# A change to a kernel

A Trainium2 kernel in raw Bass. Each change is traced through the code before it is run; then its result is given, and at the end why.

## The inputs

From the reference program:

~~~python
D_MODEL = 1024
BATCH = 1
SEQ = 512
DEPTH = 1
MIX_WIDTH = D_MODEL
CONV_WIDTH = MIX_WIDTH // 2
CONV_GROUPS = 8
CONV_K = 3
MLSTM_HEADS = 4
MLSTM_V_DIM = (MIX_WIDTH - CONV_WIDTH) // MLSTM_HEADS
MLSTM_QK_DIM = MLSTM_V_DIM // 2
CHUNK = 128
D_FF = 2816
FFN_RESIDUAL_SCALE = 0.5
EPS = 1e-6
NEG_INF = -1e30
IN_SIZES = (CONV_WIDTH, CONV_WIDTH, CONV_WIDTH,
            MLSTM_HEADS * MLSTM_QK_DIM, MLSTM_HEADS * MLSTM_QK_DIM,
            MLSTM_HEADS * MLSTM_V_DIM, MLSTM_HEADS * MLSTM_V_DIM,
            2 * MLSTM_HEADS, 2 * MLSTM_HEADS)
W_IN_COLS = sum(IN_SIZES)
N_HEADS = 16
HEAD_DIM = D_MODEL // N_HEADS
D_ATTN = N_HEADS * HEAD_DIM
BLOCK_Q = 128
SB_SCALE = HEAD_DIM ** -0.5
POOL_WINDOWS = (2, 4, 8, 16)
N_POOL_GROUPS = len(POOL_WINDOWS)
D_POOL = D_MODEL
POOL_GROUP_DIM = D_POOL // N_POOL_GROUPS
SPLITS = (D_ATTN, D_ATTN, D_ATTN, D_ATTN, D_POOL, D_POOL, D_MODEL, D_MODEL)
IN_COLS = sum(SPLITS)
_drawn_inputs = setup_inputs
def setup_inputs(seed=0):
    out = dict(first_inputs(seed))
    for name, value in second_inputs(seed + 1).items():
        if name != "x":
            out[name + "_2"] = value
    return out
def setup_inputs(seed=0):
    import zlib
    import numpy as np
    out = dict(_drawn_inputs(seed))
    spreads = {}
    factors = {'conv_b': 4.475,
     'gate_i_bias': 8.0,
     'mlstm_norm': 3.189,
     'norm_ffn2_post': 3.614,
     'norm_gain_2': 8.0,
     'b_ada_2': 8.0,
     'pool_scale_2': 8.0}
    for name, (base, spread) in spreads.items():
        noise = np.random.default_rng([zlib.crc32(name.encode()), seed]).standard_normal(out[name].shape)
        drawn = base * np.exp(spread * noise) if base else spread * noise
        out[name] = __import__('jax').numpy.asarray(drawn.astype(out[name].dtype))
    for name, factor in factors.items():
        out[name] = (out[name] * factor).astype(out[name].dtype)
    return out
~~~

## The kernel

This version passes the check below. Parts that the changes do not touch are left out, as marked.

~~~python
import concourse.bass as bass
from concourse import mybir
from contextlib import ExitStack
fp32 = mybir.dt.float32
f32r = mybir.dt.float32r
bf16 = mybir.dt.bfloat16
ALU = mybir.AluOpType
ACT = mybir.ActivationFunctionType
AX = mybir.AxisListType
P = 128
T = 512
TB = T // P
D = 1024
KD = D // P
FF = 2816
KF = FF // P
SLOT = 2048
CB = SLOT // KD
EPS = 1e-6
NEG = -1e30
ORDER = [7, 6, 4, 0, 1, 2, 3, 5]
HEADS = 4
DK = 64
DV = 128
CONV = 512
QO, KO, VO, OO, GO = 3 * CONV, 3 * CONV + 256, 3 * CONV + 512, 3 * CONV + 1024, 3 * CONV + 1536
PAIRS = 8
WINDOWS = (2, 4, 8, 16)
ZSCALE = 0.125
NFI = 2 * FF // CB
NFO = KF // 2
S_F1I = 0
S_F1O = S_F1I + NFI
S_MIX = S_F1O + NFO
S_MO = S_MIX + 12
S_F2I = S_MO + 4
S_F2O = S_F2I + NFI
S_ATT = S_F2O + NFO
S_POOL = S_ATT + 2 * PAIRS
S_FIN = S_POOL + 9
S_OUT = S_FIN + 16
S_END = S_OUT + 4
POOL_ORDER = [("u", 0), ("u", 1), ("z", 0), ("u", 2), ("z", 1), ("u", 3), ("z", 2), ("z", 3)]
MIXER = [(0, "qk", {0: [("gates",), ("ada", 0)], 1: [("ada", 1)], 2: [("ada", 2)], 3: [("ada", 3)], 4: [("ada", 4), ("sums",)],
# ... lines 45 to 66 left out
WORK = {}
# ... lines 68 to 72 left out
MIX_OUT = (0, 2, 3, 1)
MIX_READ = {entry[:2]: n + 1 for n, entry in enumerate(MIXER)}
ATT_PE = {0: [("Q", 0, 0)], 1: [("PV", 1), ("Q", 0, 1)], 2: [("V",), ("Q", 0, 2)], 4: [("T", 0, 0), ("Q", 0, 3)],
          5: [("T", 0, 1)], 6: [("Q", 1, 0)], 7: [("T", 0, 2), ("Q", 1, 1)], 8: [("T", 0, 3)], 9: [("Q", 1, 2)],
          10: [("PV", 0), ("T", 1, 0)], 11: [("Q", 1, 3)], 12: [("T", 1, 1)], 13: [("T", 1, 2)], 15: [("T", 1, 3)]}
ATT_ACT = {0: [("Q", 0, 0), ("v2",)], 1: [("Q", 0, 1), ("hi", 0)], 2: [("sum", 1), ("Q", 0, 2)], 3: [("V",), ("sz",), ("gah",)],
# ... lines 79 to 81 left out
ATT_DVE = {0: [("Q", 0, 0)], 1: [("Q", 0, 1)], 2: [("sum", 1), ("Q", 0, 2)], 3: [("V",), ("gate",), ("zs",)],
# ... lines 83 to 85 left out
ATT_LATE = ("PV", 1), ("sum", 1), ("gate",), ("gah",), ("gal",)
class Chain:
    def __init__(self, engine, sem):
        self.engine, self.sem, self.base, self.n, self.i, self.per = engine, sem, 0, 0, None, 0
    def enter(self, i, per, start=0):
        self.base, self.n, self.i, self.per = self.base + self.n - start * per, 0, i, per
    def leave(self, end):
        assert self.n == self.per, self.n
        self.base, self.n, self.i = self.base + end * self.per, 0, None
    def link(self, instruction):
        self.n += 1
        at = self.base + self.n
        if self.i is not None:
            at = self.i * self.per + at
        instruction.then_inc(self.sem, 1)
        self.engine.wait_ge(self.sem, at)
def program(nc, a, out):
    with ExitStack() as ctx:
        keep = ctx
        def sb(name, shape, dt=fp32, where=None):
            return (where or keep).enter_context(nc.sbuf_tensor(name, shape, dt))
        def sem(name):
            return ctx.enter_context(nc.semaphore(name))
# ... lines 109 to 138 left out
        h7 = sb("h7", [P, T])
        with ExitStack() as phase:
            hid = sb("hid", [P, KF, T], where=phase)
            sg = sb("sg", [P, 2, T], where=phase)
# ... lines 143 to 146 left out
            ada = sb("ada", [P, 3 * D], where=phase)
        with ExitStack() as phase:
            xtok = sb("xtok", [P, TB, D], where=phase)
        with ExitStack() as phase:
            outS = sb("outS", [P, TB, D], where=phase)
        with ExitStack() as phase:
            with ExitStack() as inner:
                gh = sb("gh", [P, KD, P], f32r, where=inner)
                gl = sb("gl", [P, KD, P], f32r, where=inner)
            with ExitStack() as inner:
                yh = sb("yh", [P, 2, 2, T], f32r, where=inner)
                yl = sb("yl", [P, 2, 2, T], f32r, where=inner)
            E = sb("E", [P, 2, TB, T], where=phase)
            Sx = sb("Sx", [P, TB, T], where=phase)
            Mb = sb("Mb", [P, 4, T], where=phase)
            mrow = sb("mrow", [64, T], where=phase)
            erow = sb("erow", [64, T], where=phase)
            vT = sb("vT", [P, 2, T], where=phase)
            vS = sb("vS", [P, 2, TB, P + 1], where=phase)
            qS = sb("qS", [P, T], where=phase)
            kS = sb("kS", [P, T], where=phase)
            ql = sb("ql", [P, T], f32r, where=phase)
            cgS = sb("cgS", [P, 2, T], where=phase)
            ux = sb("ux", [P, 2, T + 2], where=phase)
            ct = sb("ct", [P, 2, T], where=phase)
            sgo = sb("sgo", [P, HEADS, T], where=phase)
            hs = sb("hs", [P, 2, T], where=phase)
            yA = sb("yA", [P, 4, T], where=phase)
            with ExitStack() as inner:
                k2m = sb("k2m", [P, 2, T], f32r, where=inner)
                q2m = sb("q2m", [P, 2, T], f32r, where=inner)
            yB = sb("yB", [P, 4, T], where=phase)
        dt_, dg = h7, acc[:].rearrange("p (b t) -> p b t", t=P)
        y_unit = yA[:, 0:2, :], yB[:, 0:2, :], yA[:, 2:4, :], yB[:, 2:4, :]
        rsq = sq[:, 0, :]
        zrow, lrow = E[:, 0, 0, :], E[:, 0, 1, :]
        frow, brow, crow = E[0:64, 0, 2, :], E[0:64, 0, 3, :], E[0:64, 1, 0, :]
        with ExitStack() as phase:
            gah = sb("gah", [P, KD, T], f32r, where=phase)
            gal = sb("gal", [P, KD, T], f32r, where=phase)
            with ExitStack() as inner:
                wTh = sb("wTh", [P, TB, T], f32r, where=inner)
                wTl = sb("wTl", [P, TB, T], f32r, where=inner)
                Gc = sb("Gc", [P, P * TB * (TB + 1) // 2 + TB], where=inner)
                Wt = sb("Wt", [P, P * TB * (TB + 1) // 2], where=inner)
                vph = sb("vph", [P, 2, TB, P], f32r, where=inner)
                vp = sb("vp", [P, 2, TB, P], f32r, where=inner)
                zs = sb("zs", [P, T], where=inner)
                ga = sb("ga", [P, T], where=inner)
                be = sb("be", [P, 2, T], where=inner)
                g1 = sb("g1", [P, 2, T], where=inner)
                q2 = sb("q2", [P, 2, T], f32r, where=inner)
                k2 = sb("k2", [P, 2, T], f32r, where=inner)
                kl = sb("kl", [P, 2, T], f32r, where=inner)
# ... lines 201 to 211 left out
        ps = ctx.enter_context(nc.psum_tensor("ps", [P, 8, T], fp32))
# ... lines 213 to 215 left out
        slot_used = sem("slot_used")
# ... lines 217 to 220 left out
        x_ready = sem("x_ready")
# ... lines 222 to 227 left out
        t_done, ah_done, a_ready = sem("t_done"), sem("ah_done"), sem("a_ready")
# ... lines 229 to 234 left out
        edges = sem("edges")
        z_done, abs_done, ln_done, rows_done, erow_done = sem("z_done"), sem("abs_done"), sem("ln_done"), sem("rows_done"), sem("erow_done")
        wk_mm, wk_free = sem("wk_mm"), sem("wk_free")
# ... lines 238 to 259 left out
        def pcol(name, k):
            return par[:, col[name] + k:col[name] + k + 1]
        def load_vectors(engine, names, loaded):
            for name, rows in names:
                at = col[name]
                engine.dma_start(par_rows[at:at + rows, :], flat(a[name]).rearrange("(r p) -> r p", p=P)).then_inc(loaded, 16)
        def flat(ap):
            n = len(ap.shape)
            letters = " ".join("abc"[:n])
            return ap if n == 1 else ap.rearrange(f"{letters} -> ({letters})")
        def wview(name):
            w = a[name]
            w = w.rearrange("o r c -> (o r) c") if len(w.shape) == 3 else w
            return w.rearrange("(k p) c -> p k c", p=P)
        W1I, W1O = wview("w_ffn1_in"), wview("w_ffn1_out")
        W2I, W2O = wview("w_ffn2_in"), wview("w_ffn2_out")
        WMI, WMO = wview("w_mix_in"), wview("w_mix_out")
        WHI, WHO = wview("w_in_2"), wview("w_out_2")
        WBA, WBB = wview("w_branch_a_2"), wview("w_branch_b_2")
        WAD = wview("w_ada_2")
        PWV = a["pool_w_2"].rearrange("o g (k p) c -> p (o g k) c", p=P)
        evacuated = {slot: (pf_done, n) for slot, n in MIX_READ.items()}
        R_F1, R_MO, R_F2, R_OUT = 0, NFO, NFO + 4, 2 * NFO + 4
        def whole(o, last, j):
            return (bank_done, 7 * o + j + 1) if j < 7 else (slot_used, last + 1)
        X_DVE = 5
        FIRST, OTHER = slice(SLOT // 2, SLOT), slice(0, SLOT // 2)
        XB = {0: 0, 1: X_DVE, 2: X_DVE + 8, 3: X_DVE + 16, 4: X_DVE + 20}
        ACC = {stage: 6 * stage - 3 * (stage > 6) for stage in range(8)}
        T_OF = {1: 0, 3: 1, 5: 2, 6: 3, 7: 4}
        OUT_ORDER = ORDER[1:] + ORDER[:1]
        OUT_ACT, OUT_DVE = [4, 1, 7], [2, 3, 5, 0, 6]
        def span(direction, b):
            return (b * P, T) if direction == 0 else (0, (b + 1) * P)
        def gc_at(i):
            return i * (i + 1) // 2 * P + i
        def wt_of(i):
            return Wt[:, i * (i + 1) // 2 * P:(i + 1) * (i + 2) // 2 * P]
        HALF = slice(0, DK), slice(DK, 2 * DK)
        def sq6(j):
            return hid[:, j, :]
# ... lines 301 to 306 left out
            def load(n, source):
                w = raw[n % 2][:, :].rearrange("p (k c) -> p k c", k=source.shape[1])
                sp.dma_start(w, source).then_inc(raw_full[n % 2], 16)
            def load_two(n, left, right):
                w = raw[n % 2][:, :].rearrange("p (k c) -> p k c", k=KD)
                sp.dma_start(w[:, :, 0:P], left).then_inc(raw_full[n % 2], 16)
                sp.dma_start(w[:, :, P:2 * P], right).then_inc(raw_full[n % 2], 16)
# ... lines 314 to 384 left out
        def _(pool):
# ... lines 386 to 411 left out
            def add_squares(stage):
                for j in range(1, 7):
                    pool.wait_ge(sq_done, 8 * stage + j + 1)
                    if j == 1 and stage:
                        pool.wait_ge(sum_done, stage)
                    if j > 1:
                        pool.wait_ge(acc_step, ACC[stage] + j - 1)
                    nc.gpsimd.tensor_tensor(acc[:], sq[:, 0, :] if j == 1 else acc[:], sq[:, j % 2, :], ALU.add).then_inc(acc_step, 1)
            def add_residual(stage, x_stage):
                for j, k in list(enumerate(ORDER))[1:]:
                    pool.wait_ge(t_done, 8 * T_OF[stage] + j + 1)
                    nc.gpsimd.tensor_tensor(xT[:, k, :], tt[:, j % 2, :], xT[:, k, :], ALU.add).then_inc(x_ready, 1)
            add_squares(0)
            pool.wait_ge(sc_done, 1)
            with pool.Fori(0, 3 * KD) as j:
                chain.enter(j, 3)
                pool.dma_start(ada_raw[:, :, :], WAD[:, :, bass.ds(j * P, P)]).then_inc(ada_in, 16)
                pool.wait_ge(ada_in, j * 16 + 16)
                chain.link(nc.gpsimd.tensor_tensor(ada_raw[:, :, :], ada_raw[:, :, :],
                                                   sc[:, :].unsqueeze(2).to_broadcast([P, KD, P]), ALU.mult))
                chain.link(nc.gpsimd.tensor_tensor(ada_raw[:, 0:4, :], ada_raw[:, 0:4, :], ada_raw[:, 4:8, :], ALU.add))
                chain.link(nc.gpsimd.tensor_tensor(ada_raw[:, 0:2, :], ada_raw[:, 0:2, :], ada_raw[:, 2:4, :], ALU.add))
                nc.gpsimd.tensor_tensor(ada[:, bass.ds(j * P, P)], ada_raw[:, 0, :], ada_raw[:, 1, :],
                                        ALU.add).then_inc(ada_step, 1)
                pool.wait_ge(ada_step, j + 1)
            chain.leave(3 * KD)
            pool.wait_ge(rlo_done, 2)
            nc.gpsimd.memset(gh[:].bitcast(fp32), 0.0)
            nc.gpsimd.memset(gl[:].bitcast(fp32), 0.0).then_inc(gpad, 1)
            add_residual(1, 1)
            pool.wait_ge(slot_used, S_MIX)
            nc.gpsimd.memset(vS[:, :, :, P:P + 1], 1.0)
            nc.gpsimd.memset(ux[:, :, 0:1], 0.0)
            nc.gpsimd.memset(ux[:, :, T + 1:T + 2], 0.0).then_inc(edges, 1)
            add_squares(2)
            add_residual(3, 2)
            pool.wait_ge(slot_used, S_ATT)
            nc.gpsimd.memset(vph[:].bitcast(fp32), 0.0)
            nc.gpsimd.memset(kl[:].bitcast(fp32), 0.0)
            for i in range(TB):
                last = nc.gpsimd.memset(Gc[:, gc_at(i + 1) - 1:gc_at(i + 1)], 1.0)
            last.then_inc(att_init, 1)
            for j in range(1, KD, 2):
                k = ORDER[j]
                pool.wait_ge(t_done, 8 * T_OF[5] + j + 1)
                nc.gpsimd.tensor_tensor(xT[:, k, :], tt[:, j % 2, :], xT[:, k, :], ALU.add).then_inc(x_odd, 1)
            add_squares(7)
        @block.scalar
        def _(act):
            chain = Chain(act, act_self)
            load_vectors(act, vectors[:9], par_in)
            def hi(n, i=0):
                step = landed[n] - landed[n - 2] if n >= 2 else 16
                act.wait_ge(raw_full[n % 2], i * step + landed[n])
                if n >= 2:
                    act.wait_ge(slot_used, i * 2 + (n - 1))
                nc.scalar.activation(wh[n % 2][:], raw[n % 2][:], ACT.Copy).then_inc(hi_done, 1)
            def squares(stage, ready, banks=False):
                for j, k in enumerate(ORDER):
                    ready(j, k)
# ... lines 472 to 481 left out
            def root(stage):
                act.wait_ge(var_done, stage + 1)
                nc.scalar.activation(r4[:], r4[:], ACT.Sqrt).then_inc(rstd_done, 1)
            def load_root(n):
                nc.scalar.activation(scrap[:, n:n + 1], zero1[:], ACT.Sqrt)
            def pre_norm(stage, pre, x_stage, shift=False):
                squares(stage, lambda j, k: act.wait_ge(*((x_ready, XB[x_stage] + j // 2 + 1) if j % 2 == 0 else (x_odd, j // 2 + 1))))
                root(stage)
                for j, k in enumerate(ORDER):
                    act.wait_ge(t_done, 8 * T_OF[stage] + j + 1)
                    if shift:
                        nc.scalar.activation(ah[:, k, :], tt[:, j % 2, :], ACT.Identity, bias=mod[:, k:k + 1]).then_inc(ah_done, 1)
                    else:
                        nc.scalar.activation(ah[:, k, :], tt[:, j % 2, :], ACT.Copy).then_inc(ah_done, 1)
            def scaled_hi(pre, x_stage, gain, between=None):
                for j, k in enumerate(ORDER):
                    if between and j == 3:
                        between()
                    act.wait_ge(x_ready, XB[x_stage] + (j + 1 if x_stage else min(j + 1, X_DVE)))
                    nc.scalar.activation(ah[:, k, :], xT[:, k, :], ACT.Copy, scale=pcol(gain, k)).then_inc(ah_done, 1)
            def post_norm(stage, o, last):
                load_root(o)
                def ready(j, k):
                    if k == 7:
                        act.wait_ge(h7_done, o + 1)
                    else:
                        act.wait_ge(*whole(o, last, j))
                squares(stage, ready, banks=True)
                root(stage)
            def ffn(f, stage, base_in, base_out):
                def unit(j, i=0):
                    act.wait_ge(hid_ready, i * 2 + (f * NFO + j + 1))
                    if j >= 2:
                        act.wait_ge(slot_used, i * 2 + (base_out + j - 1))
                    nc.scalar.activation(rh[:, j % 2, :, :], hid[:, bass.ds(i * 4 + 2 * j, 2), :], ACT.Copy).then_inc(rhi_done, 1)
                def pair(i, units=()):
                    hi(base_in + 2, i)
                    if isinstance(i, int) and i == 0:
                        root(stage)
                    for j in units:
                        unit(j)
                    act.wait_ge(gt_done, i + (f * NFO + 1))
                    nc.scalar.activation(sg[:], gt[:], ACT.Silu).then_inc(silu_done, 1)
                    hi(base_in + 3, i)
# ... lines 526 to 545 left out
            def other_half():
                act.wait_ge(raw_full[0], landed[0])
                nc.scalar.activation(wh[0][:, OTHER], raw[0][:, OTHER], ACT.Copy).then_inc(hi_done, 1)
# ... lines 549 to 564 left out
            def from_work(step, target, view=None):
                act.wait_ge(wk_mm, WORK[step])
                source = ps[:, 4 + WORK[step] % 2, :]
                nc.scalar.activation(target, source if view is None else view(source), ACT.Copy).then_inc(wk_free, 1)
            def mixer_step(kind, *step):
                if kind == "spread":
# ... lines 571 to 652 left out
            def att_step(step, r):
# ... lines 654 to 671 left out
                elif kind == "sum":
                    act.wait_ge(pv_mm, r * 2 + 1 if h == 0 else r * 2)
                    nc.scalar.activation(pvl[HALF[h], :], ps[HALF[1 - h], 7, :], ACT.Copy).then_inc(pv_low, 1)
                elif kind == "T":
                    i = step[2]
# ... lines 677 to 703 left out
            def read_k(i):
                act.wait_ge(slot_used, i * 2 + (S_ATT + 1))
                act.wait_ge(q_mm, i * 8)
                for e in range(2):
                    last = nc.scalar.activation(k2[HALF[e], e, :], ps[HALF[e], 1, :], ACT.Copy)
                last.then_inc(qe_done, 1)
            def read_q(i):
                act.wait_ge(q_mm, i * 8)
                for e in range(2):
                    last = nc.scalar.activation(q2[HALF[e], e, :], ps[HALF[e], 0, :], ACT.Copy, scale=ZSCALE)
                last.then_inc(qe_done, 1)
            def read_k_other(i):
                act.wait_ge(qe_done, i * 3 + 1)
                for e in range(2):
                    last = nc.scalar.activation(k2[HALF[1 - e], e, :], k2[HALF[e], e, :].bitcast(fp32), ACT.Copy)
                last.then_inc(qe_done, 1)
            def att_round(r):
                ends = isinstance(r, int) and r in (0, PAIRS - 1)
                for s in range(16):
                    for step in ATT_ACT.get(s, []):
                        if ends and r == 0 and step in ATT_LATE:
                            continue
                        if ends and r == PAIRS - 1 and step[0] in ("k own", "q own", "k other"):
                            continue
                        att_step(step, r)
# ... lines 729 to 748 left out
            def pool_hi(g):
                act.wait_ge(d_done, g + 1)
                source = p1 if g in (1, 3) else p2
                nc.scalar.activation(dh[:, 2 * g:2 * g + 2, :], source[:], ACT.Copy).then_inc(dhi_done, 1)
# ... lines 753 to 772 left out
            def out_hi(j):
                act.wait_ge(mg_done, j + 1)
                nc.scalar.activation(ah[:, 2 * j:2 * j + 2, :], mg[:, 2 * j:2 * j + 2, :], ACT.Copy).then_inc(rhi_done, 1)
# ... lines 776 to 811 left out
        def _(dve):
            chain = Chain(dve, dve_self)
            def lo(n, i=0):
                dve.wait_ge(hi_done, i * 2 + (n + 1))
                nc.vector.tensor_tensor(wl[n % 2][:], raw[n % 2][:], wh[n % 2][:].bitcast(fp32), ALU.subtract).then_inc(lo_done, 1)
            def variance(stage, bank, spread=True):
                dve.wait_ge(sum_done, stage + 1)
                chain.link(nc.vector.tensor_scalar(r4[:], ps[:, bank, 0:TB], 1.0 / D, EPS, ALU.mult, ALU.add))
                nc.vector.reciprocal(r4[:], r4[:]).then_inc(var_done, 1)
                dve.wait_ge(*((rb_done if spread else rstd_done), stage + 1))
            def pre_norm(stage, pre, gain, shift=False):
                variance(stage, 4)
                def scaled(j):
                    if j >= 2:
                        dve.wait_ge(a_ready, 8 * pre + j - 1)
                    k = ORDER[j]
                    nc.vector.scalar_tensor_tensor(tt[:, j % 2, :], xT[:, k, :], gain(k), ps[:, 4, :], ALU.mult, ALU.mult).then_inc(t_done, 1)
                scaled(0)
                for j, k in enumerate(ORDER):
# ... lines 831 to 833 left out
                    if shift:
                        nc.vector.scalar_tensor_tensor(al[:, k, :], tt[:, j % 2, :], mod[:, k:k + 1], ah[:, k, :].bitcast(fp32),
                                                       ALU.add, ALU.subtract).then_inc(a_ready, 1)
                    else:
                        nc.vector.tensor_tensor(al[:, k, :], tt[:, j % 2, :], ah[:, k, :].bitcast(fp32), ALU.subtract).then_inc(a_ready, 1)
            def scaled_lo(j, pre, gain):
                k = ORDER[j]
                dve.wait_ge(ah_done, 8 * pre + j + 1)
                nc.vector.scalar_tensor_tensor(al[:, k, :], xT[:, k, :], pcol(gain, k), ah[:, k, :].bitcast(fp32),
                                               ALU.mult, ALU.subtract).then_inc(a_ready, 1)
            def add_squares(stage):
                for j in range(1, 7):
                    dve.wait_ge(sq_done, 8 * stage + j + 1)
                    dve.wait_ge(*((sum_done, stage) if j == 1 else (acc_step, ACC[stage] + j - 1)))
                    nc.vector.tensor_tensor(acc[:], sq[:, 0, :] if j == 1 else acc[:], sq[:, j % 2, :], ALU.add).then_inc(acc_step, 1)
# ... lines 849 to 853 left out
                def scaled(j):
                    if j >= 2:
                        if after:
                            dve.wait_ge(x_ready, XB[x_stage] + j - 1)
                        else:
                            dve.wait_ge(*((x_ready, XB[x_stage] + j // 2) if j % 2 == 0 else (x_odd, j // 2)))
                    k = ORDER[j]
                    dve.wait_ge(*whole(o, last, j))
                    nc.vector.scalar_tensor_tensor(tt[:, j % 2, :], ps[:, k, :] if j else h7[:], pcol(gain, k), rstd[:] if j else ps[:, 7, :],
                                                   ALU.mult, ALU.mult).then_inc(t_done, 1)
                def added(j):
                    k = ORDER[j]
                    dve.wait_ge(t_done, 8 * T_OF[stage] + j + 1)
                    nc.vector.tensor_tensor(xT[:, k, :], tt[:, j % 2, :], xT[:, k, :], ALU.add).then_inc(x_ready, 1)
# ... lines 868 to 885 left out
            def ffn(f, stage, base_in, base_out):
                r2 = rstd[:].unsqueeze(1).to_broadcast([P, 2, T])
                def unit(j, i=0):
                    dve.wait_ge(rhi_done, i * 2 + ((R_F1, R_F2)[f] + j + 1))
                    nc.vector.tensor_tensor(rl[:, j % 2, :, :], hid[:, bass.ds(i * 4 + 2 * j, 2), :],
                                            rh[:, j % 2, :, :].bitcast(fp32), ALU.subtract).then_inc(rlo_done, 1)
                def pair(i, units=()):
                    lo(base_in + 2, i)
# ... lines 894 to 932 left out
            for half, ready, done, chunks in ((FIRST, hi_first, lo_first, range(3)), (OTHER, hi_done, lo_done, range(3, KD))):
                dve.wait_ge(ready, 1)
                nc.vector.tensor_tensor(wl[0][:, half], raw[0][:, half], wh[0][:, half].bitcast(fp32), ALU.subtract).then_inc(done, 1)
                for j in chunks:
                    scaled_lo(j, 0, "norm_ffn1_pre")
# ... lines 938 to 947 left out
            def mixer_step(kind, *step):
# ... lines 949 to 975 left out
                elif kind == "prep":
                    p, h, d = step
                    u = 4 * p + 2 * h + d
                    dve.wait_ge(wk_free, WORK["bc", p, 2 * h + d])
                    dve.wait_ge(E_done, u)
                    mask = (maskF, maskB)[d]
                    nc.vector.scalar_tensor_tensor(dg, Mb[:, 2 * h + d, :].rearrange("p (b t) -> p b t", t=P), -1.0,
                                                   mask[:].unsqueeze(1).to_broadcast([P, TB, P]), ALU.mult, ALU.add).then_inc(dg_done, 1)
                elif kind == "weigh":
                    p, h, d = step
                    u = 4 * p + 2 * h + d
                    dve.wait_ge(E_done, u + 1)
                    dve.wait_ge(wk_free, WORK["S", p, h, TB - 1])
                    for b in range(TB):
                        t0, t1 = span(d, b)
# ... lines 991 to 1011 left out
                    mean = h4[:, 2 * p + h, :]
                    chain.link(nc.vector.tensor_tensor(dt_[:], hs[:, h, :], hs[:, h, :], ALU.mult))
                    chain.link(nc.vector.tensor_reduce(mean, dt_[:].rearrange("p (b d) -> p b d", d=DV), AX.X, ALU.add))
                    chain.link(nc.vector.tensor_scalar(mean, mean, 1.0 / DV, EPS, ALU.mult, ALU.add))
                    nc.vector.reciprocal(mean, mean).then_inc(hr_done, 1)
                elif kind == "hx":
                    p, h = step
                    head = 2 * p + h
                    dve.wait_ge(hsr_done, head + 1)
                    target = hs[:, h, :].rearrange("p (b d) -> p b d", d=DV)
                    nc.vector.tensor_tensor(target, target, h4[:, head, :].unsqueeze(2).to_broadcast([P, TB, DV]), ALU.mult).then_inc(hn_done, 1)
                elif kind == "hz":
                    p, h = step
                    head = 2 * p + h
                    dve.wait_ge(wk_free, WORK["hy", p, h])
                    dve.wait_ge(so_done, p + 1)
                    nc.vector.scalar_tensor_tensor((yA, yB)[p][:, 2 + h, :], tt[:, h, :], pcol("mlstm_norm", head), sgo[:, head, :],
                                                   ALU.mult, ALU.mult).then_inc(y_done, 1)
                elif kind == "conv":
                    p = step[0]
                    dve.wait_ge(*evacuated[p, "hc"])
                    for tap in (1, 0, 2):
                        for c in range(2):
                            w = pcol("conv_w", 4 * tap + 2 * p + c)
                            if tap == 1:
                                last = nc.vector.tensor_scalar(ct[:, c, :], ux[:, c, 1:T + 1], w, pcol("conv_b", 2 * p + c), ALU.mult, ALU.add)
                            else:
                                last = nc.vector.scalar_tensor_tensor(ct[:, c, :], ux[:, c, tap:tap + T], w, ct[:, c, :], ALU.mult, ALU.add)
                        chain.link(last)
                    chain.link(nc.vector.tensor_tensor(ct[:], ct[:], rstd[:].unsqueeze(1).to_broadcast([P, 2, T]), ALU.mult))
                elif kind == "split":
                    unit = MIX_OUT[step[0]]
                    dve.wait_ge(rhi_done, R_MO + step[0] + 1)
                    nc.vector.tensor_tensor(yl[:, step[0], :, :], y_unit[unit], yh[:, step[0], :, :].bitcast(fp32),
                                            ALU.subtract).then_inc(rlo_done, 1)
            for n, (p, what, during) in enumerate(MIXER):
                b = 2 * (n % 2)
                for k in range(KD):
                    if k == 3 and n and MIXER[n - 1][1] != "qk":
                        lo(S_MIX + n + 1)
                    for step in during.get(k, ()):
                        mixer_step(*step)
                dve.wait_ge(slot_used, S_MIX + n + 1)
                sums, r2 = ps[:, b:b + 2, :], rstd[:].unsqueeze(1).to_broadcast([P, 2, T])
                if what == "qk":
                    if p:
                        dve.wait_ge(wk_free, WORK["S", 0, 1, TB - 1])
                    nc.vector.tensor_tensor(kS[:], ps[:, b + 1, :], rstd[:], ALU.mult)
                    nc.vector.scalar_tensor_tensor(qS[:], ps[:, b, :], ZSCALE, rstd[:], ALU.mult, ALU.mult).then_inc(pf_done, 1)
                    lo(S_MIX + n + 2)
                    dve.wait_ge(qk_hi, p + 1)
                    for h in range(2):
                        own, other = HALF[h], HALF[1 - h]
                        nc.vector.tensor_tensor(k2m[other, h, :], kS[own, :], k2m[own, h, :].bitcast(fp32), ALU.subtract)
                        last = nc.vector.tensor_tensor(ql[own, :], qS[own, :], q2m[own, h, :].bitcast(fp32), ALU.subtract)
                    last.then_inc(qk_lo, 1)
                elif what == "v":
                    if p:
                        dve.wait_ge(wk_free, WORK["vt", 0, 1])
                    nc.vector.tensor_tensor(vT[:], sums, r2, ALU.mult).then_inc(pf_done, 1)
                elif what == "o":
                    nc.vector.tensor_tensor(sgo[:, 2 * p:2 * p + 2, :], sums, r2, ALU.mult).then_inc(pf_done, 1)
                elif what == "cg":
                    if p:
                        dve.wait_ge(*evacuated[0, "hc"])
                    nc.vector.tensor_tensor(cgS[:], sums, rsq.unsqueeze(1).to_broadcast([P, 2, T]), ALU.mult).then_inc(pf_done, 1)
                elif what == "hc":
                    dve.wait_ge(*evacuated[p, "cg"])
                    dve.wait_ge(edges, 1)
                    nc.vector.tensor_tensor(ux[:, :, 1:T + 1], cgS[:], sums, ALU.mult).then_inc(pf_done, 1)
                elif what == "bg":
                    nc.vector.tensor_tensor((yA, yB)[p][:, 0:2, :], ct[:], sums, ALU.mult).then_inc(pf_done, 1)
            for j in range(2):
                unit = MIX_OUT[2 + j]
                dve.wait_ge(rhi_done, R_MO + j + 3)
                nc.vector.tensor_tensor(al[:, 2 * j:2 * j + 2, :], y_unit[unit], ah[:, 2 * j:2 * j + 2, :].bitcast(fp32),
                                        ALU.subtract).then_inc(rlo_done, 1)
                lo(S_MO + j + 1)
            lo(S_MO + 3)
# ... lines 1091 to 1099 left out
            def att_step(step, r):
# ... lines 1101 to 1118 left out
                elif kind == "sum":
                    dve.wait_ge(pv_low, r * 2 + 1 if h == 0 else r * 2)
                    if h == 0:
                        dve.wait_ge(gah_done, r)
                        dve.wait_ge(gal_done, r)
                    nc.vector.tensor_tensor(ga[HALF[h], :], ps[HALF[h], 7, :], pvl[HALF[h], :], ALU.add).then_inc(pv_sum, 1)
                elif kind == "T":
                    i = step[2]
# ... lines 1127 to 1129 left out
                    nc.vector.tensor_tensor(wTl[place], ps[:, 6, 0:(i + 1) * P].rearrange("p (b t) -> p b t", t=P),
                                            wTh[place].bitcast(fp32), ALU.subtract).then_inc(tlo_done, 1)
                elif kind == "gate":
                    dve.wait_ge(pv_sum, r * 2)
                    dve.wait_ge(zs_done, r)
                    nc.vector.tensor_tensor(ga[:], ga[:], zs[:], ALU.mult).then_inc(ga_done, 1)
                elif kind == "gal":
                    one = slice(r - 1, r) if isinstance(r, int) else bass.ds(dve.snap(r - 1), 1)
                    dve.wait_ge(gah_done, r)
                    nc.vector.tensor_tensor(gal[:, one, :], ga[:].unsqueeze(1), gah[:, one, :].bitcast(fp32), ALU.subtract).then_inc(gal_done, 1)
                elif kind == "zs":
                    dve.wait_ge(sz_done, r + 1)
# ... lines 1142 to 1153 left out
            def lo_half(n, half, i=0):
                dve.wait_ge(hi_done, i * 2 + (n + 1))
                at = (OTHER, FIRST)[half]
                part = nc.vector.tensor_tensor(wl[n % 2][:, at], raw[n % 2][:, at], wh[n % 2][:, at].bitcast(fp32), ALU.subtract)
                if half:
                    part.then_inc(lo_done, 1)
            def read_k(i):
                dve.wait_ge(qe_done, i * 3 + 1)
                dve.wait_ge(q_mm, i * 8)
                for e in range(2):
                    nc.vector.tensor_tensor(kl[HALF[e], e, :], ps[HALF[e], 1, :], k2[HALF[e], e, :].bitcast(fp32), ALU.subtract)
            def read_q(i):
                dve.wait_ge(qe_done, i * 3 + 2)
                for e in range(2):
                    last = nc.vector.scalar_tensor_tensor(q2[HALF[1 - e], e, :], ps[HALF[e], 0, :], ZSCALE, q2[HALF[e], e, :].bitcast(fp32),
                                                          ALU.mult, ALU.subtract)
                last.then_inc(ke_done, 1)
            def att_round(r):
                ends = isinstance(r, int) and r in (0, PAIRS - 1)
                for s in range(16):
                    for step in ATT_DVE.get(s, []):
                        if ends and r == 0 and step in ATT_LATE:
                            continue
                        if ends and r == PAIRS - 1 and step[0] in ("k low", "q low"):
                            continue
                        att_step(step, r)
# ... lines 1180 to 1187 left out
            def pooled(g):
# ... lines 1189 to 1200 left out
                nc.vector.scalar_tensor_tensor(target[:, :, w:T], source[:, :, w:T], 1.0 / w, uS[:, :, w:T],
                                               ALU.mult, ALU.subtract).then_inc(d_done, 1)
            def pooled_lo(g):
                target = p1 if g in (1, 3) else p2
                dve.wait_ge(dhi_done, g + 1)
                nc.vector.tensor_tensor(dl[:, 2 * g:2 * g + 2, :], target[:], dh[:, 2 * g:2 * g + 2, :].bitcast(fp32),
                                        ALU.subtract).then_inc(dlo_done, 1)
            def pool_slot(j):
                kind, g = POOL_ORDER[j]
                if kind == "z":
                    dve.wait_ge(zsig, g + 1)
                    nc.vector.tensor_tensor(zb[:, 2 * g:2 * g + 2, :], sb2[:], ps[:, 2 * (j % 2):2 * (j % 2) + 2, :], ALU.mult).then_inc(zb_done, 1)
# ... lines 1213 to 1230 left out
            for g in range(4):
# ... lines 1232 to 1244 left out
                nc.vector.tensor_tensor(dl[:, 2 * g:2 * g + 2, :], part[:], dh[:, 2 * g:2 * g + 2, :].bitcast(fp32),
                                        ALU.subtract).then_inc(ybl_done, 1)
            lo(S_FIN + 1)
            def out_lo(j):
                dve.wait_ge(rhi_done, R_OUT + j + 1)
                nc.vector.tensor_tensor(al[:, 2 * j:2 * j + 2, :], mg[:, 2 * j:2 * j + 2, :], ah[:, 2 * j:2 * j + 2, :].bitcast(fp32),
                                        ALU.subtract).then_inc(rlo_done, 1)
            def branches(c):
                last = isinstance(c, int) and c == 3
                for j in range(4):
                    n = S_FIN + j
                    dve.wait_ge(hi_done, c * 4 + (n + 3))
                    nc.vector.tensor_tensor(wl[n % 2][:], raw[n % 2][:], wh[n % 2][:].bitcast(fp32), ALU.subtract).then_inc(lo_done, 1)
                    if j == 1:
                        dve.wait_ge(sm_done, c * 2 + 1)
# ... lines 1260 to 1278 left out
            def gained(j):
                k = ORDER[j]
                dve.wait_ge(x_ready, XB[4] + j + 1)
                if j >= 3:
                    dve.wait_ge(ot_mm, j - 2)
                target = h7[:] if k == 7 else tt[:, j % 2, :]
                nc.vector.tensor_scalar(target, xT[:, k, :], pcol("final_gain_2", k), None, ALU.mult).then_inc(t_done, 1)
# ... lines 1286 to 1298 left out
        def _(pe):
            def three(bank, w, m, start, stop):
                nc.tensor.matmul(bank, w[0], m[0], start=start, stop=False)
                nc.tensor.matmul(bank, w[0], m[1], start=False, stop=False)
                return nc.tensor.matmul(bank, w[1], m[0], start=False, stop=stop)
            def in_slot(n, i, banks, moving, steps=None, ready=None, each=2, halves=False):
                if not halves:
                    pe.wait_ge(lo_done, i * each + (n + 1))
# ... lines 1307 to 1317 left out
                last.then_inc(slot_used, 1)
            def out_slot(n, i, moving, ready, first=False, blocks=range(KD), before=None):
                pe.wait_ge(lo_done, i * 2 + (n + 1))
                pe.wait_ge(rlo_done, ready)
                for kk in range(2):
                    for c in blocks:
                        if kk == 0 and before:
                            before(c)
                        at = slice(kk * D + c * P, kk * D + (c + 1) * P)
                        end = three(ps[:, c, :], (wh[n % 2][:, at], wl[n % 2][:, at]), (moving[0][:, kk, :], moving[1][:, kk, :]),
                                    first and kk == 0, False)
                end.then_inc(slot_used, 1)
            def last_slot(n, moving, ready, o, stage, before=None, whole_bank=None):
# ... lines 1331 to 1342 left out
                for j in (6, 7):
                    if whole_bank:
                        whole_bank(j)
            def sums(stage, bank):
                for step in range(2):
                    if step == 0:
                        pe.wait_ge(acc_step, ACC[stage] + 6)
                    else:
                        pe.wait_ge(sq_done, 8 * stage + 8)
                    source = acc[:] if step == 0 else sq[:, 1, :]
                    for b in range(TB):
                        last = nc.tensor.matmul(ps[:, bank, b:b + 1], source[:, b * P:(b + 1) * P], ones[:, 0:1],
                                                start=step == 0 and b == 0, stop=step == 1 and b == TB - 1)
                last.then_inc(sum_done, 1)
            def spread(stage, bank):
                pe.wait_ge(rstd_done, stage + 1)
                for b in range(TB):
                    last = nc.tensor.transpose(ps[:, bank, b * P:(b + 1) * P], r4[:, b:b + 1].to_broadcast([P, P]), ident[:])
                last.then_inc(rb_done, 1)
            def ffn(f, pre, stage, base_in, base_out, o):
                def pair(i):
                    first = isinstance(i, int) and i == 0
                    if not first:
                        pe.wait_ge(gt_done, i + f * NFO)
                        in_slot(base_in, i, 0, (ah, al))
                    else:
                        if f:
                            pe.wait_ge(t_done, 8 * T_OF[3] + 2)
                        in_slot(base_in, 0, 6, (ah, al), ready=pre, halves=base_in == 0)
                    if f or not first:
                        pe.wait_ge(ut_done, i + f * NFO)
                    in_slot(base_in + 1, i, 2, (ah, al), steps=norm if first else None)
                def norm(k):
                    if k == 4:
                        sums(stage, 4)
                    elif k == 6:
                        spread(stage, 4)
# ... lines 1380 to 1382 left out
                def unit(j, i=0, **more):
                    out_slot(base_out + j, i, (rh[:, j % 2, :, :], rl[:, j % 2, :, :]), i * 2 + ((R_F1, R_F2)[f] + j + 1), **more)
                def free(c):
                    if c == 0:
                        pe.wait_ge(gt_done, (f + 1) * NFO)
                    if c == 2:
                        pe.wait_ge(ut_done, (f + 1) * NFO)
# ... lines 1390 to 1405 left out
            pe.wait_ge(x_ready, 1)
            nc.tensor.transpose(ps[:, 7, 0:n_par], par_rows[0:n_par, :], ident[0:n_par, 0:n_par]).then_inc(xt_mm, 1)
            ffn(0, 0, 0, S_F1I, S_F1O, 0)
            def use_work(*step):
                if WORK[step] > 2:
                    pe.wait_ge(wk_free, WORK[step] - 2)
                return ps[:, 4 + WORK[step] % 2, :]
            def mixer_step(kind, *step):
# ... lines 1414 to 1420 left out
                elif kind == "ada":
                    pe.wait_ge(ada_step, 3 * KD)
                    for j in range(3 * step[0], 3 * step[0] + 3):
                        last = nc.tensor.matmul(ps[:, 7, j:j + 1], ada[:, j * P:(j + 1) * P], ones[:, 0:1], start=True, stop=True)
                    if step[0] == 7:
                        last.then_inc(ada_mm, 1)
                elif kind == "sums":
                    sums(2, 4)
                elif kind == "spread":
                    spread(2, 4)
                elif kind == "cols":
                    pe.wait_ge(erow_done, 1)
                    bank = use_work(kind)
                    for w, source in enumerate((crow, erow)):
                        for b in range(TB):
                            at = (w * TB + b) * 64
                            last = nc.tensor.transpose(bank[:, at:at + 64], source[:, b * P:(b + 1) * P], ident[0:64, 0:64])
                    last.then_inc(wk_mm, 1)
                elif kind == "bc":
                    p, u = step
                    pe.wait_ge(rows_done, 1)
                    row = 32 * (u % 2) + 2 * p + u // 2
                    nc.tensor.matmul(use_work(kind, *step), ident[0:64, row:row + 1].to_broadcast([64, P]), mrow[:],
                                     start=True, stop=True).then_inc(wk_mm, 1)
                elif kind == "S":
                    p, h, b = step
                    pe.wait_ge(qk_lo, p + 1)
                    bank, at = use_work(kind, *step), slice(b * P, (b + 1) * P)
                    nc.tensor.matmul(bank, k2m[:, h, at], q2m[:, h, :], start=True, stop=False)
                    nc.tensor.matmul(bank, k2m[HALF[h], h, at], ql[HALF[h], :], start=False, stop=True).then_inc(wk_mm, 1)
                elif kind == "vt":
                    p, h = step
                    pe.wait_ge(*evacuated[p, "v"])
                    bank = use_work(kind, *step)
                    for b in range(TB):
                        last = nc.tensor.transpose(bank[:, b * P:(b + 1) * P], vT[:, h, b * P:(b + 1) * P], ident[:])
                    last.then_inc(wk_mm, 1)
                elif kind == "mm":
                    p, h, d = step
                    u = 4 * p + 2 * h + d
                    pe.wait_ge(p_ready, u + 1)
                    pe.wait_ge(wk_free, WORK["vt", p, h])
                    pe.wait_ge(mod_done, 1)
                    pe.wait_ge(h_done, u)
                    pe.wait_ge(edges, 1)
                    for w in range(2):
                        seen = [(t, b) for t in (2 * w, 2 * w + 1) for b in (range(t + 1) if d == 0 else range(t, TB))]
                        for j, (t, b) in enumerate(seen):
                            at = (t - 2 * w) * (DV + 1)
                            last = nc.tensor.matmul(ps[:, 6 + w, at:at + DV + 1], E[:, u % 2, b, t * P:(t + 1) * P], vS[:, h, b, :],
                                                    start=j == 0, stop=j == len(seen) - 1)
                    last.then_inc(u_mm, 1)
                elif kind == "hy":
                    p, h = step
                    pe.wait_ge(hn_done, 2 * p + h + 1)
                    bank = use_work(kind, *step)
                    for b in range(TB):
                        last = nc.tensor.transpose(bank[:, b * P:(b + 1) * P], hs[:, h, b * P:(b + 1) * P], ident[:])
                    last.then_inc(wk_mm, 1)
            for n, (p, what, during) in enumerate(MIXER):
                if n >= 2:
                    pe.wait_ge(*evacuated[MIXER[n - 2][:2]])
                def steps(k):
                    for step in during.get(k, ()):
                        mixer_step(*step)
                in_slot(S_MIX + n, 0, 2 * (n % 2), (ah, al), steps=steps)
            def free(c):
                if c == 4:
                    pe.wait_ge(wk_free, len(WORK))
                    pe.wait_ge(h_done, 8)
                if c == 0:
                    pe.wait_ge(*evacuated[1, "hc"])
                if c == 2:
                    pe.wait_ge(*evacuated[1, "bg"])
# ... lines 1495 to 1512 left out
            def att_step(step, r):
                kind, h = step[0], step[1] if len(step) > 1 else 0
                if kind == "Q":
# ... lines 1516 to 1523 left out
                    nc.tensor.matmul(bank[:, 0:n], q2[:, h, i * P:n], kl[:, h, 0:n], start=False, stop=False)
                    nc.tensor.matmul(bank[:, i * P:n], identb[:], maskS[:], start=False, stop=True).then_inc(q_mm, 1)
                elif kind == "V":
                    pe.wait_ge(ve_done, r + 1)
# ... lines 1528 to 1550 left out
            def steps_of(j, r):
                def steps(k):
                    for step in ATT_PE.get(8 * j + k, []):
                        if isinstance(r, int) and r == 0 and step in ATT_LATE:
                            continue
                        att_step(step, r)
                return steps
            def last_values(k):
                if k == 1:
                    att_step(("PV", 1), PAIRS)
            in_slot(S_ATT, 0, 0, (ah, al), ready=3)
            in_slot(S_ATT + 1, 0, 2, (ah, al))
            def att_round(r):
                pe.wait_ge(qe_done, r * 3 + 3)
                pe.wait_ge(ke_done, r + 1)
                in_slot(S_ATT + 2, r, 0, (ah, al), steps=steps_of(0, r))
                pe.wait_ge(ve_done, r + 1)
                pe.wait_ge(zs_done, r + 1)
                in_slot(S_ATT + 3, r, 2, (ah, al), steps=steps_of(1, r))
# ... lines 1570 to 1612 left out
            def free(c):
                if c == 0:
                    pe.wait_ge(sm_done, 8)
                if c == 2:
                    pe.wait_ge(m_done, 8)
# ... lines 1618 to 1620 left out
            def turn(j):
                k = ORDER[j]
                pe.wait_ge(t_done, 8 * T_OF[7] + j + 1)
                for b in range(TB):
                    source = h7[:, b * P:(b + 1) * P] if k == 7 else tt[:, j % 2, b * P:(b + 1) * P]
                    last = nc.tensor.transpose(ps[:, k, b * P:(b + 1) * P], source, ident[:])
                last.then_inc(ot_mm, 1)
# ... lines 1628 to 1630 left out
def kernel(**inputs):
# ... lines 1632 to 1637 left out
    for name, value in inputs.items():
        value = np.ascontiguousarray(value)
        arrays["in_" + name] = value
        aps[name] = nc.dram_tensor("in_" + name, value.shape, m.dt.from_np(value.dtype), kind="ExternalInput").ap()
    out = nc.dram_tensor("out_0", (1, T, D), m.dt.float32, kind="ExternalOutput").ap()
# ... lines 1643 to 1645 left out
~~~

## The check

Each version is built for the chip and then run in the instruction-level simulator with its race detector on. The run must end, and the outputs must be finite and agree with the reference within bounds. A version can fail by a data race, a semaphore race, a deadlock, NaN or inf, wrong values, a read of memory that it has not written, or a refusal by the build. The simulator fills memory that was never written with NaN and refuses most reads of bytes that still belong to an earlier tile.

## Change 1, to the kernel above

~~~diff
--- before.py
+++ after.py
@@ -165,9 +165,10 @@
             vS = sb("vS", [P, 2, TB, P + 1], where=phase)
             qS = sb("qS", [P, T], where=phase)
             kS = sb("kS", [P, T], where=phase)
-            ql = sb("ql", [P, T], f32r, where=phase)
             cgS = sb("cgS", [P, 2, T], where=phase)
             ux = sb("ux", [P, 2, T + 2], where=phase)
+            with ExitStack() as inner:
+                ql = sb("ql", [P, 2, T], f32r, where=inner)
             ct = sb("ct", [P, 2, T], where=phase)
             sgo = sb("sgo", [P, HEADS, T], where=phase)
             hs = sb("hs", [P, 2, T], where=phase)
@@ -440,6 +441,7 @@
             nc.gpsimd.memset(gl[:].bitcast(fp32), 0.0).then_inc(gpad, 1)
             add_residual(1, 1)
             pool.wait_ge(slot_used, S_MIX)
+            nc.gpsimd.memset(ql[:].bitcast(fp32), 0.0)
             nc.gpsimd.memset(vS[:, :, :, P:P + 1], 1.0)
             nc.gpsimd.memset(ux[:, :, 0:1], 0.0)
             nc.gpsimd.memset(ux[:, :, T + 1:T + 2], 0.0).then_inc(edges, 1)
@@ -1030,6 +1032,7 @@
                 elif kind == "conv":
                     p = step[0]
                     dve.wait_ge(*evacuated[p, "hc"])
+                    dve.wait_ge(wk_free, WORK["S", 1, 1, TB - 1])
                     for tap in (1, 0, 2):
                         for c in range(2):
                             w = pcol("conv_w", 4 * tap + 2 * p + c)
@@ -1060,10 +1063,11 @@
                     nc.vector.scalar_tensor_tensor(qS[:], ps[:, b, :], ZSCALE, rstd[:], ALU.mult, ALU.mult).then_inc(pf_done, 1)
                     lo(S_MIX + n + 2)
                     dve.wait_ge(qk_hi, p + 1)
+                    dve.wait_ge(edges, 1)
                     for h in range(2):
                         own, other = HALF[h], HALF[1 - h]
                         nc.vector.tensor_tensor(k2m[other, h, :], kS[own, :], k2m[own, h, :].bitcast(fp32), ALU.subtract)
-                        last = nc.vector.tensor_tensor(ql[own, :], qS[own, :], q2m[own, h, :].bitcast(fp32), ALU.subtract)
+                        last = nc.vector.tensor_tensor(ql[own, h, :], qS[own, :], q2m[own, h, :].bitcast(fp32), ALU.subtract)
                     last.then_inc(qk_lo, 1)
                 elif what == "v":
                     if p:
@@ -1445,9 +1449,10 @@
                 elif kind == "S":
                     p, h, b = step
                     pe.wait_ge(qk_lo, p + 1)
+                    pe.wait_ge(edges, 1)
                     bank, at = use_work(kind, *step), slice(b * P, (b + 1) * P)
                     nc.tensor.matmul(bank, k2m[:, h, at], q2m[:, h, :], start=True, stop=False)
-                    nc.tensor.matmul(bank, k2m[HALF[h], h, at], ql[HALF[h], :], start=False, stop=True).then_inc(wk_mm, 1)
+                    nc.tensor.matmul(bank, k2m[:, h, at], ql[:, h, :], start=False, stop=True).then_inc(wk_mm, 1)
                 elif kind == "vt":
                     p, h = step
                     pe.wait_ge(*evacuated[p, "v"])
~~~

### Trace

1. The hunks in diff order:
 - `ql` grows from [P, T] to [P, 2, T] f32r (4096 bytes per partition). It moves behind `ux` into an `inner` stack that closes before `ct` is allocated.
 - Pool gains a memset of `ql` ahead of the `vS` and `ux` memsets.
 - `conv` on DVE gains a wait on `wk_free` for `WORK["S", 1, 1, 3]`.
 - The `qk` branch gains a wait on `edges`, and its write becomes `ql[own, h, :]`.
 - PE step "S" gains a wait on `edges`, and its second matmul takes full-height `k2m[:, h, at]` and `ql[:, h, :]`.

2. Addresses, relative to the phase base. E takes 16384, Sx 8192, Mb 8192, mrow and erow 2048 each, vT 4096 and vS 2·4·129·4 = 4128, which reaches 45088. Then qS ends at 47136 and kS at 49184. Before, ql ended at 51232, cgS at 55328, ux at 59440 and ct at 63552. Now cgS ends at 53280 and ux at 57392. `ql` and `ct` both hold 57408 to 61504. Later buffers move down 2048, so space shrinks.

3. Are the matmul values still right? For h=0, `own` is partitions 0-63. `ql[0:64, 0]` holds the q remainder, and partitions 64-127 keep the memset's zero. `k2m[64:128, 0]` holds the k remainder, written by `k2m[other, h, :]`, so its product with zero adds nothing. h=1 mirrors this. The added half of the contraction is finite: k2m is written before `qk_lo`, and the first S matmul already reads all of it. At p=1 only the same `own` halves are rewritten, so the zeros survive as long as `ct` has not been written in between.

4. Is the memset ordered before the DVE write? Three Pool memsets follow it, and the last increments `edges`. Each Q7 core takes its share of the instructions in turn, and completion needs all eight cores. The last completion therefore implies that this memset's shares are finished. `dve.wait_ge(edges, 1)` precedes the `ql` writes, and PE waits too. The memset goes through `.bitcast(fp32)`, and Pool may write SBUF.

5. Can the new `edges` waits hang? Pool needs `slot_used` S_MIX, raised after ffn1's slots, and `t_done` counts from the stage 1 post-norm. Both precede DVE's first `qk` read, which waits for `slot_used` S_MIX+1. PE reaches "S" only after `qk_lo`, so its wait is already met.

6. Does the memset hit live bytes of an earlier phase? `hid` and `sg` end at 45056+4096 = 49152. The buffers of lines 143 to 146 are left out, and `ada` (12288 bytes) follows them. PE may read `ada` in mixer slot 0 while Pool memsets. The old `ux` memsets touched bytes near 55328, 57380 and 59436 at that same time without a race. An `ada` starting between 49152 and 59436 would cover one of them, so it starts at 59440 or higher. Only a start below 61504 would collide, and the printed lines do not settle that. An operand buffer there, last read by PE in ffn1, is closed by `slot_used`.

7. Is `ql` rewritten while PE reads it? At p=1 the branch waits for `wk_free, WORK["S", 0, 1, TB - 1]` before its writes. That release follows the last p=0 S matmul.

8. `ct` now overwrites `ql`. The last reader is S(1,1,3); its `wk_mm` leads to the evacuation and `wk_free`, and conv waits for that before its first tap. PE completes matmuls in order, so S(1,0,·) is covered too. This also keeps the zeros whole until p=1 is done. The data ordering holds on every schedule.

9. Can the conv wait deadlock at p=0? It needs `qk` for p=1, the p=1 S steps and their evacuation, none of them behind conv 0 on DVE. The table's lines 45 to 66 are left out. Printed hints: `yh` and `yl` fill exactly E's 16384 bytes, and "split" for units 0 and 1 runs as a mixer step, so unit 7 must be through E before the table ends. `free` names hc and bg of p=1 as the last bank users. These point to the mLSTM projections coming early and the convolutions late. They do not prove that weigh(1,0,1), which may have to free Sx for S(1,1), precedes conv 0.

10. Operands: `ql[own, h, :]`, `qS[own, :]` and `q2m[own, h, :]` start in one quadrant. The new matmul reads 128 partitions on both sides into one 512-column bank. Both are legal.

11. Values, write ordering and space close. The riskiest new access is conv 0's write of `ct` over `ql`, closed against a race by `dve.wait_ge(wk_free, WORK["S", 1, 1, TB - 1])`. The remaining risks are a hang at that wait if the hidden table puts conv 0 early, and, less likely, a collision with `ada`. The forecast is a pass.

Verdict before the run: it passes the check (chance of passing: 70 in 100).

### Result

The version passed the check. It also gave the right result on a Trainium2 chip.

## Why change 1 passed

A near version failed with a data race:

~~~text
RaceCondition: Serialization hazard (Pool instruction with Q7 core 4 writing SBUF partitions 64-79 then Pool instruction with Q7 core 0 writing SBUF partitions 64-79): the earlier instruction is Pool instruction #187 and engine Pool is only synchronized with Pool instructions through #185 when the current instruction issues; two Q7 cores both reading, or both writing, the same 16 SBUF partitions at the same time can corrupt data and hang the Pool engine (seen on trn2 hardware). Make the Pool engine wait for the earlier instruction's completion before it issues the current one.
Earlier instruction:
[cut]
~~~

From that version to this one:

~~~diff
--- before.py
+++ after.py
@@ -442,6 +442,5 @@
             add_residual(1, 1)
             pool.wait_ge(slot_used, S_MIX)
-            for h in range(2):
-                nc.gpsimd.memset(ql[HALF[1 - h], h, :].bitcast(fp32), 0.0)
+            nc.gpsimd.memset(ql[:].bitcast(fp32), 0.0)
             nc.gpsimd.memset(vS[:, :, :, P:P + 1], 1.0)
             nc.gpsimd.memset(ux[:, :, 0:1], 0.0)
@@ -1065,4 +1064,5 @@
                     lo(S_MIX + n + 2)
                     dve.wait_ge(qk_hi, p + 1)
+                    dve.wait_ge(edges, 1)
                     for h in range(2):
                         own, other = HALF[h], HALF[1 - h]
~~~

The weak place is the Pool memset of `ql`, which follows the adds of `add_residual(1, 1)`. The message gives the rule: a Pool instruction whose Q7 cores would write partitions that other cores are still writing needs a wait on the earlier one. The cores are counted from the operand's start partition.

`nc.gpsimd.memset(ql[:].bitcast(fp32), 0.0)` starts at partition 0, like the adds, so core 4 keeps partitions 64-79. The near version cleared `ql[HALF[1 - h], h, :]`. At h=0 that starts at partition 64, so core 0 writes 64-79, where core 4 of a full-height instruction may still be writing. Instruction #187 is likely the last add (j=7). Its `t_done` wait reaches back through `dve.wait_ge(x_ready, XB[x_stage] + j - 1)` to the j=5 add, which fits "only synchronized with Pool instructions through #185". `pool.wait_ge(slot_used, S_MIX)` evidently added nothing.

The whole-buffer memset also covers the halves that DVE writes as `ql[own, h, :]`, which the near version left alone. Hence the added `dve.wait_ge(edges, 1)`: `edges` rises on the last memset of this group, the second of `ux`. Dropping only that wait was not run.

The trace in hindsight. The forecast was right. One detail of step 9 is false: "split" takes its unit from `MIX_OUT[step[0]]`, with `MIX_OUT = (0, 2, 3, 1)`, so steps 0 and 1 split units 0 and 2, not 0 and 1; the overlap of `yh` and `yl` with E does not depend on it. Step 4 decided the order of memset and DVE write. Its "Each Q7 core takes its share of the instructions in turn" holds, and each core keeps the same partitions because these memsets all start at partition 0. The trace never stated that condition, nor compared the new memset's start with the full-height adds before it, so the near version's hazard went unexamined.

Steps 6 and 9 rested on left-out lines. The pass settles both doubts: no collision of `ql` with `ada` was reported, and conv's wait on `WORK["S", 1, 1, TB - 1]` does not hang. Step 8 holds, with the numbering of `WORK` unseen. Recounted, `ql` and `ct` both occupy 57408 to 61504 of the phase.

To carry over. When a Pool memset is added behind other Pool instructions without a completion wait, compare start partitions, since a shifted start gives the same 16 partitions to another Q7 core. If it is widened to full height to avoid this, order it before every engine that writes the newly covered part.
